# FFN hidden-block transpose: layout of the transposed halves, the DMA that fills them, its semaphore units and the merge back to fp32

A Trainium2 kernel in raw Bass, reviewed for correctness before it was run.

## The reference

~~~python
import jax, jax.numpy as jnp
from jax import lax
import numpy as np
D_MODEL = 2048
BATCH = 1
SEQ = 256
DEPTH = 2
HEAD_DIM = 64
A_Q_HEADS = D_MODEL // (2 * HEAD_DIM)
A_KV_HEADS = 2
A_WINDOW = 128
B_HEADS = D_MODEL // (2 * HEAD_DIM)
C_HEADS = D_MODEL // HEAD_DIM
C_PAIRS = ((128, 1), (512, 4), (2048, 16))
BLOCK = 128
D_FF = ((8 * D_MODEL // 3 + 255) // 256) * 256
N_EVEN = (DEPTH + 1) // 2
N_ODD = DEPTH // 2
EVEN_IN = (A_Q_HEADS + 2 * A_KV_HEADS + 3 * B_HEADS) * HEAD_DIM
EVEN_OUT = (A_Q_HEADS + B_HEADS) * HEAD_DIM
ODD_IN = 3 * C_HEADS * HEAD_DIM
ODD_OUT = C_HEADS * HEAD_DIM
RMS_EPS = 1e-6
kernel_name = 'hybrid_swa_sink_stickbreak_dilated'
def rmsnorm(x, gain):
    xf = x.astype(jnp.float32)
    y = xf * lax.rsqrt(jnp.mean(xf * xf, axis=-1, keepdims=True) + RMS_EPS)
    return (y * gain.astype(jnp.float32)).astype(x.dtype)
def alibi_slopes(n):
    return jnp.exp2(-8.0 * jnp.arange(1, n + 1, dtype=jnp.float32) / n)
def band_blocks(t):
    b, g, l, h, dh = t.shape
    nb = l // BLOCK
    tp = jnp.pad(t, ((0, 0), (0, 0), (BLOCK, 0), (0, 0), (0, 0)))
    prev = tp[:, :, :l].reshape(b, g, nb, BLOCK, h, dh)
    cur = t.reshape(b, g, nb, BLOCK, h, dh)
    return jnp.concatenate([prev, cur], axis=3)
def band_geometry(nb):
    i = jnp.arange(BLOCK)[:, None]
    j = jnp.arange(2 * BLOCK)[None, :]
    dist = i + BLOCK - j
    key_pos = jnp.arange(nb)[:, None] * BLOCK - BLOCK + jnp.arange(2 * BLOCK)[None, :]
    return dist, key_pos >= 0
def swa_sink_attention(q, k, v, sinks, slopes):
    b, s, hq, dh = q.shape
    hkv = k.shape[2]
    grp = hq // hkv
    nb = s // BLOCK
    qb = q.reshape(b, nb, BLOCK, hkv, grp, dh)
    kb = band_blocks(k[:, None])[:, 0]
    vb = band_blocks(v[:, None])[:, 0]
    sc = jnp.einsum('bnqhgd,bnkhd->bnhgqk', qb, kb).astype(jnp.float32) * dh ** -0.5
    dist, kvalid = band_geometry(nb)
    valid = (dist >= 0) & (dist < A_WINDOW) & kvalid[:, None, :]
    sc = sc - slopes.reshape(hkv, grp, 1, 1) * dist.astype(jnp.float32)
    sc = jnp.where(valid[:, None, None], sc, -jnp.inf)
    sink = sinks.astype(jnp.float32).reshape(hkv, grp)[..., None]
    m = jnp.maximum(sc.max(-1), sink)
    p = jnp.exp(sc - m[..., None])
    den = p.sum(-1) + jnp.exp(sink - m)
    o = jnp.einsum('bnhgqk,bnkhd->bnqhgd', p, vb) / jnp.moveaxis(den, -1, 2)[..., None]
    return o.reshape(b, s, hq * dh).astype(q.dtype)
def stick_breaking_attention(q, k, v):
    b, s, h, dh = q.shape
    nb = s // BLOCK
    qt = q.transpose(0, 2, 1, 3)
    kt = k.transpose(0, 2, 1, 3)
    vt = v.transpose(0, 2, 1, 3)
    key_pos = jnp.arange(s)
    def one_block(n):
        qb = lax.dynamic_slice_in_dim(qt, n * BLOCK, BLOCK, axis=2)
        z = jnp.einsum('bhqd,bhkd->bhqk', qb, kt).astype(jnp.float32) * dh ** -0.5
        q_pos = n * BLOCK + jnp.arange(BLOCK)
        causal = key_pos[None, :] < q_pos[:, None]
        log_keep = jnp.where(causal, jax.nn.log_sigmoid(-z), 0.0)
        between = lax.cumsum(log_keep, axis=3, reverse=True) - log_keep
        w = jnp.where(causal, jnp.exp(jax.nn.log_sigmoid(z) + between), 0.0)
        return jnp.einsum('bhqk,bhkd->bhqd', w, vt)
    o = lax.map(one_block, jnp.arange(nb))
    return o.transpose(1, 0, 3, 2, 4).reshape(b, s, h * dh).astype(q.dtype)
def dilated_branch(q, k, v, slopes, window, dilation):
    b, s, h, dh = q.shape
    l = s // dilation
    lp = -(-l // BLOCK) * BLOCK
    nb = lp // BLOCK
    def by_residue(t):
        t = t.reshape(b, l, dilation, h, dh).transpose(0, 2, 1, 3, 4)
        return jnp.pad(t, ((0, 0), (0, 0), (0, lp - l), (0, 0), (0, 0)))
    qb = by_residue(q).reshape(b, dilation, nb, BLOCK, h, dh)
    kb = band_blocks(by_residue(k))
    vb = band_blocks(by_residue(v))
    sc = jnp.einsum('bgnqhd,bgnkhd->bgnhqk', qb, kb).astype(jnp.float32) * dh ** -0.5
    dist, kvalid = band_geometry(nb)
    valid = (dist >= 0) & (dist <= window // dilation) & kvalid[:, None, :]
    sc = sc - slopes[:, None, None] * (dist * dilation).astype(jnp.float32)
    sc = jnp.where(valid[:, None], sc, -jnp.inf)
    m = sc.max(-1)
    p = jnp.exp(sc - m[..., None])
    den = p.sum(-1)
    num = jnp.einsum('bgnhqk,bgnkhd->bgnqhd', p, vb)
    def back(t):
        t = t.reshape((b, dilation, lp) + t.shape[4:])[:, :, :l]
        t = jnp.moveaxis(t, 1, 2)
        return t.reshape((b, s) + t.shape[3:])
    return back(num), back(jnp.moveaxis(m, -1, 3)), back(jnp.moveaxis(den, -1, 3))
def dilated_mixture(q, k, v, slopes):
    b, s, h, dh = q.shape
    branches = [dilated_branch(q, k, v, slopes, w, d) for (w, d) in C_PAIRS]
    m_all = jnp.stack([br[1] for br in branches])
    wts = jnp.exp(m_all - m_all.max(0))
    num = wts[0][..., None] * branches[0][0]
    den = wts[0] * branches[0][2]
    for idx in range(1, len(branches)):
        num = num + wts[idx][..., None] * branches[idx][0]
        den = den + wts[idx] * branches[idx][2]
    out = num / den[..., None]
    return out.reshape(b, s, h * dh).astype(q.dtype)
def swiglu(h, w_gate, w_up, w_down):
    return (jax.nn.silu(h @ w_gate) * (h @ w_up)) @ w_down
def setup_inputs(seed: int = 0) -> dict:
    key = jax.random.key(seed)
    ks = jax.random.split(key, 15)
    def normal(k, shape, scale):
        return jax.random.normal(k, shape, jnp.float32) * scale
    out_scale = (2.0 * DEPTH) ** -0.5
    return {
        'x': normal(ks[0], (BATCH, SEQ, D_MODEL), 1.0),
        'attn_norm': 1.0 + normal(ks[1], (DEPTH, D_MODEL), 0.1),
        'ffn_norm': 1.0 + normal(ks[2], (DEPTH, D_MODEL), 0.1),
        'even_w_in': normal(ks[3], (N_EVEN, D_MODEL, EVEN_IN), D_MODEL ** -0.5),
        'even_q_norm': 1.0 + normal(ks[4], (N_EVEN, HEAD_DIM), 0.1),
        'even_k_norm': 1.0 + normal(ks[5], (N_EVEN, HEAD_DIM), 0.1),
        'even_sinks': normal(ks[6], (N_EVEN, A_Q_HEADS), 0.5),
        'even_w_out': normal(ks[7], (N_EVEN, EVEN_OUT, D_MODEL), EVEN_OUT ** -0.5 * out_scale),
        'odd_w_in': normal(ks[8], (N_ODD, D_MODEL, ODD_IN), D_MODEL ** -0.5),
        'odd_q_norm': 1.0 + normal(ks[9], (N_ODD, HEAD_DIM), 0.1),
        'odd_k_norm': 1.0 + normal(ks[10], (N_ODD, HEAD_DIM), 0.1),
        'odd_w_out': normal(ks[11], (N_ODD, ODD_OUT, D_MODEL), ODD_OUT ** -0.5 * out_scale),
        'ffn_w_gate': normal(ks[12], (DEPTH, D_MODEL, D_FF), D_MODEL ** -0.5),
        'ffn_w_up': normal(ks[13], (DEPTH, D_MODEL, D_FF), D_MODEL ** -0.5),
        'ffn_w_down': normal(ks[14], (DEPTH, D_FF, D_MODEL), D_FF ** -0.5 * out_scale),
    }
def reference(x, attn_norm, ffn_norm, even_w_in, even_q_norm, even_k_norm, even_sinks,
              even_w_out, odd_w_in, odd_q_norm, odd_k_norm, odd_w_out,
              ffn_w_gate, ffn_w_up, ffn_w_down):
    b, s, _ = x.shape
    slopes_a = alibi_slopes(A_Q_HEADS)
    slopes_c = alibi_slopes(C_HEADS)
    split_even = (A_Q_HEADS * HEAD_DIM,
                  (A_Q_HEADS + A_KV_HEADS) * HEAD_DIM,
                  (A_Q_HEADS + 2 * A_KV_HEADS) * HEAD_DIM,
                  (A_Q_HEADS + 2 * A_KV_HEADS + B_HEADS) * HEAD_DIM,
                  (A_Q_HEADS + 2 * A_KV_HEADS + 2 * B_HEADS) * HEAD_DIM)
    for i in range(DEPTH):
        j = i // 2
        h = rmsnorm(x, attn_norm[i])
        if i % 2 == 0:
            proj = h @ even_w_in[j]
            qa, ka, va, qb, kb, vb = jnp.split(proj, split_even, axis=-1)
            qa = rmsnorm(qa.reshape(b, s, A_Q_HEADS, HEAD_DIM), even_q_norm[j])
            ka = rmsnorm(ka.reshape(b, s, A_KV_HEADS, HEAD_DIM), even_k_norm[j])
            va = va.reshape(b, s, A_KV_HEADS, HEAD_DIM)
            oa = swa_sink_attention(qa, ka, va, even_sinks[j], slopes_a)
            ob = stick_breaking_attention(qb.reshape(b, s, B_HEADS, HEAD_DIM),
                                          kb.reshape(b, s, B_HEADS, HEAD_DIM),
                                          vb.reshape(b, s, B_HEADS, HEAD_DIM))
            mixed = jnp.concatenate([oa, ob], axis=-1) @ even_w_out[j]
        else:
            proj = h @ odd_w_in[j]
            qc, kc, vc = jnp.split(proj, 3, axis=-1)
            qc = rmsnorm(qc.reshape(b, s, C_HEADS, HEAD_DIM), odd_q_norm[j])
            kc = rmsnorm(kc.reshape(b, s, C_HEADS, HEAD_DIM), odd_k_norm[j])
            vc = vc.reshape(b, s, C_HEADS, HEAD_DIM)
            mixed = dilated_mixture(qc, kc, vc, slopes_c) @ odd_w_out[j]
        x = x + mixed
        h = rmsnorm(x, ffn_norm[i])
        x = x + swiglu(h, ffn_w_gate[i], ffn_w_up[i], ffn_w_down[i])
    return x
_drawn_inputs = setup_inputs
def setup_inputs(seed=0):
    import zlib
    import numpy as np
    out = dict(_drawn_inputs(seed))
    spreads = {}
    factors = {'even_q_norm': 6.21,
     'even_k_norm': 5.646,
     'even_sinks': 23.683,
     'odd_q_norm': 4.162,
     'odd_k_norm': 4.096}
    for name, (base, spread) in spreads.items():
        noise = np.random.default_rng([zlib.crc32(name.encode()), seed]).standard_normal(out[name].shape)
        drawn = base * np.exp(spread * noise) if base else spread * noise
        out[name] = __import__('jax').numpy.asarray(drawn.astype(out[name].dtype))
    for name, factor in factors.items():
        out[name] = (out[name] * factor).astype(out[name].dtype)
    return out
~~~

## The kernel before

This version passed the check below.

Parts that the change does not touch are left out, as marked.

~~~python
from contextlib import ExitStack, contextmanager
import numpy as np
import concourse.bass as bass
from concourse import mybir
F32 = mybir.dt.float32
F32R = mybir.dt.float32r
U16 = mybir.dt.uint16
ALU = mybir.AluOpType
ACT = mybir.ActivationFunctionType
AX_X = mybir.AxisListType.X
P = 128
HD = 64
GROUP = 8
NB = 512
CHUNK = 4 * NB
HALF = CHUNK // 2
RAW = 4
SPLIT = 4
AHEAD = 3
EPS = 1e-6
NEG = -1e30
S384 = 3 * P
BODY = ("seven", "eight", "eight", "seven", "eight", "eight", "eight", "eight")
PARTS = {"seven": ("two", "one", "sums_a", "sums_b"), "eight": ("pair", "pair")}
KINDS = tuple(kind for of in BODY for kind in PARTS[of])
FIRST_K = 4
SEVENS = tuple((FIRST_K + i) % len(BODY) for i, of in enumerate(BODY) if of == "seven")
# ... lines 28 to 33 left out
PAIRS = GROUP // 2
VISITS_A = ((4, (), (0, 1)), (12, (0,), (2, 3)), (20, (1, 2), (4, 5)), (28, (3, 4), (6, 7)), (36, (5, 6), ()), (38, (7,), ()))
CHAINS_A = ((4, 9), (8, 13), (12, 17), (16, 21), (20, 25), (24, 29), (28, 33), (31, 36))
VISITS_B = ((40, 44, 47, 51, 54, 58, 62, 66, 70, 73, 76), (0, 1, 2, 3, None, 4, 5, 6, 7), 2)
TURN_A = (7, 9, 11, 13, 15, 17, 19, 20)
class Count:
    def __init__(self):
        self.c, self.per, self.i = 0, 0, None
    def past(self, n):
        return self.i is not None or self.c >= n
    def value(self, more=0, unit=1):
        at = (self.c + more) * unit
        return at if self.i is None else self.i * (self.per * unit) + at
    def slot(self, ring, more=0):
        assert self.per % ring == 0
        return (self.c + more) % ring
    def turn(self, ring, more=0, plus=0, unit=1):
        at = ((self.c + more) // ring + plus) * unit
        return at if self.i is None else self.i * (self.per // ring * unit) + at
class Counts:
    def __init__(self):
# ... lines 55 to 71 left out
        self.pair = Count()
        self.hT = Count()
        self.kt = Count()
        self.sets = [Count(), Count()]
    @contextmanager
    def loop(self, eng, rounds, sets=(0, 0), **per):
        known = {"half": self.half, "chunk": self.chunk, "made": self.made, "raw": self.raw, "up": self.up,
                 "sums": self.sums, "mix": self.mix, "direct": self.direct, "norm": self.norm, "qkT": self.qkT, "pair": self.pair,
                 "hT": self.hT, "kt": self.kt}
        every = [(v, per.get(k, 0)) for k, v in known.items()] + list(zip(self.sets, sets))
        start = [v.c for v, _ in every]
# ... lines 83 to 89 left out
def steps_at(slots, k):
    at, pairs, lag = slots
    visit, later = [], []
    for i, t in enumerate(at):
        qk, mid, pv = (pairs[v] if 0 <= v < len(pairs) else None for v in (i, i - 1, i - lag))
        gone = sum(v is not None for v in pairs[:max(i - lag, 0)])
        if t == k:
            visit = [("mid", mid, gone), ("pv", pv, gone), ("qk", qk, gone), ("hi", pv, gone)]
# ... lines 98 to 106 left out
def chain_steps(j, t, at, merge):
    return [(what, j, 0, 0) for what, k in (("score", at), ("scale", at + 1), ("words", at + 2),
                                            ("merge low", merge), ("merge high", merge + 1)) if k == t]
def steps_a(t):
# ... lines 111 to 153 left out
def decoder_kernel(nc, widths, x_in, attn_norm, ffn_norm, even_w_in, even_q_norm, even_k_norm, even_sinks,
                   even_w_out, odd_w_in, odd_q_norm, odd_k_norm, odd_w_out, w_gate, w_up, w_down,
                   consts, bias_in, out):
    _, SEQ, D = x_in.shape
    FF = w_gate.shape[2]
    MT = SEQ // P
    KT = D // P
    JB = D // NB
    XQ = 3
    FB = FF // NB
    FK = FF // P
    NA = even_sinks.shape[1]
    NC = D // HD
    CG = NC // GROUP
    assert MT == 2 and KT == 16 and JB == 4 and NA == 2 * GROUP and FF % NB == 0
    AQ, AK = NA * HD, 2 * HD
    OFF, at = {}, 0
    for name, width in widths.items():
        OFF[name] = at
        at += width
    BIG = ("b_keep", "b_mask", "tri", "ones")
    CONSTS = len(widths) - 1 - len(BIG) + 8 + 1
    EXTRA = len(KINDS) - 2 * len(BODY)
    HALVES = 4 + 8 * 8 + 2 * 4 * 8 + 3 * CG * 8 + 2 * (2 * FB * 8 + (FB - 2) * EXTRA + FK * 2)
    BQ = AQ + 2 * AK
    with ExitStack() as ctx:
        def sb(name, shape, dt, stack=ctx):
            return stack.enter_context(nc.sbuf_tensor(name, shape, dt))
        def sem(name):
            return ctx.enter_context(nc.semaphore(name))
        sb("to_2k", [P, 480], F32)
        raw = sb("raw", [P, RAW, CHUNK], F32)
        w_hi = sb("w_hi", [P, SPLIT, HALF], F32R)
        w_lo = sb("w_lo", [P, SPLIT, HALF], F32R)
        xT_hi = sb("xT_hi", [P, KT, SEQ], F32R)
        xT_lo = sb("xT_lo", [P, KT, SEQ], F32R)
        x = sb("x", [P, MT, D], F32)
        with ExitStack() as s0:
            sums = sb("sums", [P, 4, NB], F32, s0)
        with ExitStack() as s1:
            stage_hi = sb("stage_hi", [P, 4, SEQ], F32R, s1)
            stage_lo = sb("stage_lo", [P, 4, SEQ], F32R, s1)
            hT = sb("hT", [P, FK, SEQ], F32, s1)
            silu_g = sb("silu_g", [P, MT, NB], F32, s1)
            hid = sb("hid", [P, MT, NB], F32, s1)
            words = sb("words", [P, 2, MT, NB], U16, s1)
            wordsT = sb("wordsT", [P, 2, 4, SEQ], U16, s1)
            form_hi = sb("form_hi", [P, len(SEVENS), 4, P], F32R, s1)
            form_lo = sb("form_lo", [P, len(SEVENS), 4, P], F32R, s1)
        shared = words[:, :, :, :].rearrange("p w m n -> p (w m n)").bitcast(F32).rearrange("p (m n) -> p m n", n=NB)
        xs_sum = sums[:, 0:2, :].rearrange("p f (t s) -> p f t s", t=2)
        forms = sums[:, 2:4, :].rearrange("p f (c q) -> p f c q", q=P)
        oT_hi = sb("oT_hi", [P, KT, SEQ], F32R)
        oT_lo = sb("oT_lo", [P, KT, SEQ], F32R)
        q_nat = sb("q_nat", [P, MT, NB], F32)
        k_nat = sb("k_nat", [P, MT, NB], F32)
        v_nat = sb("v_nat", [P, MT, NB], F32)
        qT = sb("qT", [P, 4, SEQ], F32)
        kT = sb("kT", [P, 4, SEQ], F32)
        sq = sb("sq", [P, MT, NB], F32)
        n_words = sq[:, :, :].rearrange("p m n -> p (m n)").bitcast(U16).rearrange("p (w m n) -> p w m n", w=2, m=MT)
        k_words = k_nat[:, :, :].rearrange("p m n -> p (m n)").bitcast(U16).rearrange("p (w m n) -> p w m n", w=2, m=MT)
        s_buf = sb("s_buf", [P, 2, S384], F32)
        p_buf = sb("p_buf", [P, 2, S384], F32)
        t_buf = sb("t_buf", [P, 2, S384], F32)
        with ExitStack() as s3:
            p_words = sb("p_words", [P, 2, 2, 2, S384], U16, s3)
        t_hi = sb("t_hi", [P, 2, S384], F32R)
        t_lo = sb("t_lo", [P, 2, S384], F32R)
        p_wordsT = sb("p_wordsT", [P, 2, 2, 2, S384], U16)
        bias = sb("bias", [P, 2, 2, S384], F32)
        t_two = sb("t_two", [P, 2, S384], F32)
        tri_r = sb("tri_r", [P, P], F32R)
        n_wordsT = sb("n_wordsT", [P, 2, MT, 4, P], U16)
        q_wordsT = q_nat[:, :, :].rearrange("p m n -> p (m n)").bitcast(U16).rearrange(
            "p (w m t q) -> p w m t q", w=2, m=MT, t=4)
        x_wordsT = (n_wordsT[:, :, :, :, :], q_wordsT)
        c = {n: sb(n, [P, w], F32) for n, w in widths.items()}
        ident = c["ident"]
        gains = sb("gains", [P, 2 * 2 * KT], F32)
        qk_gain = sb("qk_gain", [P, 4], F32)
        sinks = sb("sinks", [P, NA], F32)
        sumsq = sb("sumsq", [P, MT, JB], F32)
        msq = sb("msq", [P, MT], F32)
        rstd = sb("rstd", [P, MT], F32)
        hsum = sb("hsum", [P, MT * GROUP], F32)
# ... lines 240 to 245 left out
        acc_all = ctx.enter_context(nc.psum_tensor("acc", [P, 4, NB], F32))
        acc = [acc_all[:, i, :] for i in range(4)]
        work_all = ctx.enter_context(nc.psum_tensor("work", [P, 4, NB], F32))
# ... lines 249 to 305 left out
        p_turned = [sem(f"p_turned{i}") for i in range(2)]
        wordsT_loaded = sem("wordsT_loaded")
        hT_ready = sem("hT_ready")
        shi_ready = sem("shi_ready")
# ... lines 310 to 362 left out
        TURNS_B = ((19, (31, 32), 35, q_nat, qT, NA // 2), (32, (38, 39), None, k_nat, kT, NA // 2),
                   (41, (53, 54), 55, q_nat, qT, NA // 2 + PAIRS), (49, (56, 57), None, k_nat, kT, NA // 2 + PAIRS))
        def walk(eng, e):
# ... lines 366 to 368 left out
            def half(hi="plain", lo="plain", **what):
                e.half(hi=hi, lo=lo, **what)
                n.half.c += 1
            def evacuate(dst, acc_set, pairs=0):
                e.evacuate(dst, acc_set, pairs)
                n.sets[acc_set].c += 1
# ... lines 375 to 905 left out
        def _(act):
            def split(kind="plain"):
# ... lines 908 to 913 left out
                elif kind in ("plain", "pair", "two"):
                    act.wait_ge(raw_loaded[r // 2], n.raw.turn(2 * RAW, plus=1, unit=16))
                if kind in ("pair", "two"):
                    act.wait_ge(up_loaded[n.up.slot(2 * RAW) // 2], n.up.turn(2 * RAW, plus=1, unit=16))
                if kind in ("sums_a", "sums_b"):
                    act.wait_ge(sums_made, n.sums.value(unit=3))
                if n.made.past(SPLIT):
                    act.wait_ge(half_used, n.made.value(1 - SPLIT))
# ... lines 922 to 924 left out
            def begin():
# ... lines 926 to 931 left out
                act.wait_ge(gains_ready, 1)
            def evacuate(dst, acc_set, pairs):
                n = e.n
                act.wait_ge(half_used, n.half.value())
                act.wait_ge(rstd_ready, n.rms.value())
                if dst is v_nat:
                    act.wait_ge(o_done, n.pair.value(pairs))
                elif n.turn.c:
                    act.wait_ge(n_split, n.turn.c)
# ... lines 941 to 947 left out
            def nat_merge(dst, w, turn, scored):
                if w == 0:
                    act.wait_ge(n_turned, 16 * turn)
                    act.wait_ge(s_done, scored)
                whole = dst[:, :, :].rearrange("p t s -> p (t s)").bitcast(U16).rearrange(
                    "p (t m q w) -> p t m q w", t=4, m=MT, w=2)
                for m in range(MT):
                    last = act.activation(whole[:, :, m, :, w], n_wordsT[:, w, m, :, :], ACT.Copy)
                last.then_inc(n_merged, 1)
            def x_merge(j, turn):
# ... lines 958 to 960 left out
                if j >= 2:
                    act.wait_ge(xT_ready, n.xT.value(-1))
                whole = (qT, kT)[b][:, :, :].rearrange("p t s -> p (t s)").bitcast(U16).rearrange(
                    "p (t m q w) -> p t m q w", t=4, m=MT, w=2)
                for m in range(MT):
                    last = act.activation(whole[:, :, m, :, 0], x_wordsT[b][:, 0, m, :, :], ACT.Copy)
                last.then_inc(x_merged, 1)
            def x_take(gain, j, turn):
# ... lines 969 to 991 left out
            def first_tiles():
                act.wait_ge(xT_done, 1)
                for kt in range(2):
                    last = act.activation(xT_hi[:, kt, :], xT_banks(0, None)[0][:, kt * SEQ:(kt + 1) * SEQ],
                                          ACT.Copy, scale=gains[:, kt:kt + 1])
                last.then_inc(xhi_ready, 1)
            def xT_high(gain, j, needs, pair):
                act.wait_ge(xT_done, e.n.on_pe.value(1))
                for t in range(0 if e.n.xT.c else 2, 4):
                    kt = 4 * j + t
                    last = act.activation(xT_hi[:, kt, :],
                                          xT_banks(j, pair)[t // 2][:, (t % 2) * SEQ:(t % 2 + 1) * SEQ],
                                          ACT.Copy, scale=gains[:, gain * KT + kt:gain * KT + kt + 1])
                    if t % 2:
# ... lines 1006 to 1031 left out
            def attend(what, j, gone, kind, kt0, slope, kv, scored=None):
# ... lines 1033 to 1036 left out
                if what == "hi":
                    act.wait_ge(o_done, pair)
                    if two:
                        act.wait_ge(s_done, n.pair.value(scored))
                    dst = oT_hi[:, bass.ds(kt0 + j, 1), :].rearrange("p a (m q) -> p (a m) q", m=MT)
                    act.activation(dst, out_banks(j), ACT.Copy).then_inc(ohi_ready, 1)
                soft = pair if kv is not None else pair - NA // 2
                if what in ("merge low", "merge high"):
                    b, w = (soft - 1) % 2, int(what == "merge high")
                    if w == 0:
                        act.wait_ge(p_turned[b], 16 * ((soft + 1) // 2))
                        act.wait_ge(o_done, n.pair.value(max(j - 1, 0)))
                    whole = (t_two if two and j % 2 else t_buf)[:, :, :].rearrange("p h k -> p (h k)").bitcast(U16).rearrange("p (n w) -> p n w", w=2)
                    act.activation(whole[:, :, w], p_wordsT[:, b, w, :, :].rearrange("p h k -> p (h k)"),
                                   ACT.Copy).then_inc(pt_merged, 1)
                if (what, kind) == ("rest", "stick"):
# ... lines 1053 to 1071 left out
                    last.then_inc(p_made, 1)
                if (what, kind) == ("qk", "stick"):
                    act.wait_ge(s_done, pair)
                    act.wait_ge(mid_ready, before)
                    k = pair - NA // 2
                    act.activation(s_buf[:, :, :], score_banks(j), ACT.Abs).then_inc(abs_ready, 1)
                    act.wait_ge(abs_ready, k)
                    act.activation(s_buf[:, :, :], s_buf[:, :, :], ACT.Exp, scale=-1.0).then_inc(exp_ready, 1)
                    act.wait_ge(exp_ready, k)
                    act.activation(s_buf[:, :, :], s_buf[:, :, :], ACT.Ln, bias=1.0).then_inc(log_ready, 1)
            def gate(acc_set, banks):
                n = e.n
                act.wait_ge(half_used, n.half.value())
                act.wait_ge(rstd_ready, n.rms.value())
                if n.sets[1].past(1):
                    act.wait_ge(acc_free[1], n.sets[1].value())
                for m in range(MT):
                    last = act.activation(silu_g[:, m, :], banks[m][:, :], ACT.Silu, scale=rstd[:, m:m + 1])
                last.then_inc(acc_free[acc_set], 1)
            def x_forms(k):
                if k == 4:
                    act.wait_ge(form_made, 3 * e.n.ffn.value())
                    act.activation(form_hi[:, :, :, :], forms, ACT.Copy).then_inc(fhi_ready, 1)
            def direct_out(i):
                n = e.n
                if i == 0:
                    act.wait_ge(words_ready, n.hT.value(1))
                    act.wait_ge(acc_free[1], n.sets[1].value())
                    act.wait_ge(half_used, n.half.value(-1))
                    act.activation(silu_g[:, 0, :], work[0][:, :], ACT.Copy).then_inc(direct_free, 1)
                    act.activation(hid[:, 0, :], work[2][:, :], ACT.Copy)
                if i == 1:
                    act.wait_ge(half_used, n.half.value(1))
                    act.activation(silu_g[:, 1, :], work[1][:, :], ACT.Copy).then_inc(direct_free, 2)
                if i == 2:
                    act.activation(hid[:, 1, :], work[3][:, :], ACT.Copy).then_inc(direct_free, 1)
            def mix(i):
                n = e.n
                if i == 0:
                    act.wait_ge(wordsT_loaded, n.hT.value(unit=4 * 16))
                    act.wait_ge(half_used, n.half.value(-1))
                    act.activation(shared[:, 0, :], one_g, ACT.Copy).then_inc(one_out, 1)
                if i in (2, 4):
                    m = i // 2 - 1
                    act.wait_ge(mixed, n.mix.value(unit=MT) + m + 1)
                    act.activation(silu_g[:, m, :], silu_g[:, m, :], ACT.Silu, scale=rstd[:, m:m + 1]).then_inc(gated, 1)
                if i == 7:
                    n.mix.c += 1
            def hidden_turn():
                n = e.n
                act.wait_ge(words_ready, n.hT.value(1))
                act.nop(nofuse=True)
                for w in range(2):
                    for m in range(MT):
                        act.dma_start_transpose(wordsT[:, w, :, m * P:(m + 1) * P],
                                                words[:, w, m, :]).then_inc(wordsT_loaded, 16)
            def stage(kt, t):
                n = e.n
                act.wait_ge(hT_ready, n.hT.value())
                if n.kt.past(4):
                    act.wait_ge(half_used, n.half.value(-4))
                act.activation(stage_hi[:, t, :], hT[:, bass.ds(kt, 1), :].rearrange("p a b -> p (a b)"),
                               ACT.Copy).then_inc(shi_ready, 1)
            e = Steps(begin=begin, first_tiles=first_tiles, second_high=lambda: xT_high(0, 1, None, None),
                      first_split=lambda k: split(), half=lambda hi, **w: split(hi), x_forms=x_forms,
                      direct_out=direct_out, mix=mix, evacuate=evacuate,
                      evacuate_kv=evacuate_kv, xT=xT_high, squares=squares, qkT=qkT, attend=attend,
                      x_merge=x_merge, x_take=x_take, gate=gate, hidden_turn=hidden_turn, stage=stage, nat_merge=nat_merge, nat_scale=nat_scale)
            walk(act, e)
        @block.vector
        def _(dve):
            def split(kind="plain"):
                n = e.n
                if n.made.i is None and n.made.c >= HALVES:
                    return
                s, r = n.made.slot(SPLIT), n.raw.slot(2 * RAW)
                dve.wait_ge(hi_ready, n.made.value(1))
                out, src = split_views(kind, s, r)
                dve.tensor_tensor(w_lo[:, s, 0:out], src, w_hi[:, s, 0:out].bitcast(F32), ALU.subtract).then_inc(lo_ready, 1)
                split_over(n, kind)
            def make_sums(step, f, more):
                n = e.n
                assert (n.raw.c + more) % 2 == 0
                chunk = raw[:, n.raw.slot(2 * RAW, more) // 2, :].rearrange("p (b n) -> p b n", n=NB)
                if step == 0:
                    dve.wait_ge(lo_ready, n.made.value((-7, -3)[f]))
                    dve.wait_ge(flo_ready, n.ffn.value())
                    dve.wait_ge(raw_loaded[n.raw.slot(2 * RAW, more) // 2], n.raw.turn(2 * RAW, more, plus=1, unit=16))
                    dve.wait_ge(up_loaded[n.up.slot(2 * RAW, more) // 2], n.up.turn(2 * RAW, more, plus=1, unit=16))
                    dve.tensor_tensor(sums[:, 2:4, :], chunk[:, 1:3, :],
                                      chunk[:, 0:1, :].broadcast_to([P, 2, NB]), ALU.add).then_inc(sums_made, 1)
                else:
                    dve.wait_ge(sums_made, n.sums.value(unit=3) + step)
                    out, a, b = ((1, sums[:, 2, :], chunk[:, 2, :]), (0, sums[:, 1, :], chunk[:, 3, :]))[step - 1]
                    dve.tensor_tensor(sums[:, out, :], a, b, ALU.add).then_inc(sums_made, 1)
            def x_forms(k):
# ... lines 1168 to 1175 left out
                if k == 1:
                    dve.wait_ge(x_summed, done)
                    dve.tensor_tensor(forms[:, :, 1, :], xs_sum[:, :, 0, P:SEQ], xs_sum[:, :, 1, P:SEQ], ALU.subtract)
                    dve.tensor_tensor(forms[:, :, 2, :], xs_sum[:, :, 0, 0:P], xs_sum[:, :, 0, P:SEQ],
                                      ALU.subtract).then_inc(form_made, 1)
                if k == 2:
                    dve.wait_ge(form_made, 3 * done - 2)
                    dve.tensor_tensor(forms[:, :, 3, :], forms[:, :, 2, :], xs_sum[:, :, 1, P:SEQ], ALU.add).then_inc(form_made, 1)
                    dve.wait_ge(form_made, 3 * done - 1)
                    dve.tensor_tensor(forms[:, :, 0, :], xs_sum[:, :, 1, 0:P], forms[:, :, 3, :], ALU.subtract).then_inc(form_made, 1)
# ... lines 1186 to 1188 left out
            def mix(i):
                n = e.n
                made, t = n.mix.value(unit=2), n.mix.value(unit=MT)
                if i == 1:
                    dve.wait_ge(half_used, n.half.value(-i - 1))
                    dve.wait_ge(direct_free, n.direct.value(unit=4))
                    dve.wait_ge(one_out, n.mix.value(1))
                    dve.tensor_tensor(shared[:, 0, :], shared[:, 0, :], six, ALU.subtract).then_inc(mix_made, 1)
# ... lines 1197 to 1227 left out
            def nat_words(src, plain):
# ... lines 1229 to 1232 left out
                if n.turn.c:
                    dve.wait_ge(n_turned, 16 * n.turn.c)
                pairs = src[:, :, :].rearrange("p m n -> p (m n)").bitcast(U16).rearrange("p (n w) -> p n w", w=2)
                for w in range(2):
                    last = dve.tensor_copy(n_words[:, w, :, :].rearrange("p m n -> p (m n)"), pairs[:, :, w])
                last.then_inc(n_split, 1)
            def first_tiles():
                dve.wait_ge(xhi_ready, 1)
                for kt in range(2):
                    last = dve.scalar_tensor_tensor(
                        out=xT_lo[:, kt, :], in0=xT_banks(0, None)[0][:, kt * SEQ:(kt + 1) * SEQ],
                        scalar=gains[:, kt:kt + 1], in1=xT_hi[:, kt, :].bitcast(F32), op0=ALU.mult, op1=ALU.subtract)
                last.then_inc(first_lo, 1)
            def key_merge(dst, w, turn, scored):
                if w == 0:
                    dve.wait_ge(n_turned, 16 * turn)
                    dve.wait_ge(s_done, scored)
                whole = dst[:, :, :].rearrange("p t s -> p (t s)").bitcast(U16).rearrange(
                    "p (t m q w) -> p t m q w", t=4, m=MT, w=2)
                for m in range(MT):
                    last = dve.tensor_copy(whole[:, :, m, :, w], n_wordsT[:, w, m, :, :])
                last.then_inc(n_merged, 1)
            def x_words(j):
# ... lines 1256 to 1260 left out
                if n.x_turn.c >= 2:
                    dve.wait_ge(x_turned[b], 16 * (n.x_turn.c // 2))
                pairs = x[:, :, j * NB:(j + 1) * NB].bitcast(U16).rearrange("p m (n w) -> p m n w", w=2)
                for w in range(2):
                    last = dve.tensor_copy((n_words, k_words)[b][:, w, :, :], pairs[:, :, :, w])
                last.then_inc(x_split, 1)
            def x_merge(j, turn):
                n, b = e.n, (turn - 1) % 2
                dve.wait_ge(x_turned[b], 16 * ((turn + 1) // 2))
                dve.wait_ge(s_done, n.pair.value())
                whole = (qT, kT)[b][:, :, :].rearrange("p t s -> p (t s)").bitcast(U16).rearrange(
                    "p (t m q w) -> p t m q w", t=4, m=MT, w=2)
                for m in range(MT):
                    last = dve.tensor_copy(whole[:, :, m, :, 1], x_wordsT[b][:, 1, m, :, :])
                last.then_inc(x_merged, 1)
            def x_take(gain, j, turn):
                b = (turn - 1) % 2
                for t in range(4):
                    kt = 4 * j + t
                    if t % 2 == 0:
                        dve.wait_ge(xhi_ready, e.n.xT.value(unit=2) + t // 2 + 1)
                    last = dve.scalar_tensor_tensor(
                        out=xT_lo[:, kt, :], in0=(qT, kT)[b][:, t, :],
# ... lines 1284 to 1286 left out
            def xT_low(gain, j, needs, pair):
                for t in range(0 if e.n.xT.c else 2, 4):
                    kt = 4 * j + t
                    if t % 2 == 0:
                        dve.wait_ge(xhi_ready, e.n.xT.value(unit=2) + t // 2 + 1)
                    last = dve.scalar_tensor_tensor(
                        out=xT_lo[:, kt, :], in0=xT_banks(j, pair)[t // 2][:, (t % 2) * SEQ:(t % 2 + 1) * SEQ],
                        scalar=gains[:, gain * KT + kt:gain * KT + kt + 1], in1=xT_hi[:, kt, :].bitcast(F32),
                        op0=ALU.mult, op1=ALU.subtract)
# ... lines 1296 to 1321 left out
            def attend(what, j, gone, kind, kt0, slope, kv, scored=None):
# ... lines 1323 to 1325 left out
                if what == "lo":
                    dve.wait_ge(ohi_ready, pair)
                    at = bass.ds(kt0 + j, 1)
                    halves = "p a (m q) -> p (a m) q"
                    banks = out_banks(j)
# ... lines 1331 to 1360 left out
                if (what, kind) == ("scale", "soft"):
# ... lines 1362 to 1371 left out
                    last.then_inc(mid_ready, 1)
                if what == "words":
                    at = (soft - 1) % 2
                    dve.wait_ge(mid_ready, pair)
                    if soft > 2:
                        dve.wait_ge(p_turned[at], 16 * ((soft - 1) // 2))
                    parts = p_buf[:, :, :].rearrange("p h k -> p (h k)").bitcast(U16).rearrange("p (n w) -> p n w", w=2)
                    for w in range(2):
                        last = dve.tensor_copy(p_words[:, at, w, :, :].rearrange("p h k -> p (h k)"), parts[:, :, w])
# ... lines 1381 to 1394 left out
            def partial(banks, j):
                n = e.n
                dve.wait_ge(half_used, n.half.value())
                dve.wait_ge(sumsq_ready, n.rms.value(unit=JB))
                for m in range(MT):
                    xs = x[:, m, j * NB:(j + 1) * NB]
# ... lines 1401 to 1405 left out
                dve.wait_ge(half_used, n.half.value())
                for s in range(2):
                    dve.wait_ge(acc_free[s], n.sets[s].value())
                for m in range(MT):
                    xs = x[:, m, j * NB:(j + 1) * NB]
                    last = dve.tensor_tensor(xs, banks[m][:, :], xs, ALU.add)
                last.then_inc(x_ready, 1)
            def down_residual(j, behind):
                n = e.n
                final = n.x.c >= 3 * JB
                halves = n.x.c // (2 * JB) * 2 + j // 2
                dve.wait_ge(sumsq_ready, n.rms.value(unit=JB))
                for m in range(MT):
                    at = MT * (j % 2) + m
                    if at < 2 * MT - 1:
                        dve.wait_ge(sums_done, halves * (2 * MT - 1) + at + 1)
                    else:
                        dve.wait_ge(half_used, n.half.value(-behind))
                    xs = x[:, m, j * NB:(j + 1) * NB]
                    last = dve.tensor_tensor(xs, down_bank[j][m][:, :], xs, ALU.add)
                    if final:
                        last.then_inc(result_ready, 1)
                if not final:
                    last.then_inc(x_ready, 1)
            def up(acc_set, banks):
                n = e.n
                dve.wait_ge(half_used, n.half.value())
                dve.wait_ge(acc_free[0], n.sets[0].value())
                if n.hT.past(1):
                    dve.wait_ge(words_ready, n.hT.value())
                for m in range(MT):
                    last = dve.scalar_tensor_tensor(out=hid[:, m, :], in0=banks[m][:, :],
                                                    scalar=rstd[:, m:m + 1], in1=silu_g[:, m, :],
                                                    op0=ALU.mult, op1=ALU.mult)
                last.then_inc(acc_free[acc_set], 1)
            def hidden_words():
                n = e.n
                dve.wait_ge(acc_free[1], n.sets[1].value())
                if n.hT.past(1):
                    dve.wait_ge(wordsT_loaded, n.hT.value(unit=4 * 16))
                pairs = hid[:, :, :].rearrange("p m n -> p (m n)").bitcast(U16).rearrange("p (n w) -> p n w", w=2)
                for w in range(2):
                    last = dve.tensor_copy(words[:, w, :, :].rearrange("p m n -> p (m n)"), pairs[:, :, w])
                last.then_inc(words_ready, 1)
            def hidden(j):
                n = e.n
                dve.wait_ge(wordsT_loaded, n.hT.value(1, unit=4 * 16))
                pairs = hT[:, bass.ds(j * 4, 4), :].rearrange("p a q -> p (a q)").bitcast(U16)
                for w in range(2):
                    last = dve.tensor_copy(pairs.rearrange("p (n w) -> p n w", w=2)[:, :, w],
                                           wordsT[:, w, :, :].rearrange("p a q -> p (a q)"))
                last.then_inc(hT_ready, 1)
            def stage(kt, t):
                dve.wait_ge(shi_ready, e.n.kt.value(1))
                dve.tensor_tensor(stage_lo[:, t, :], hT[:, bass.ds(kt, 1), :].rearrange("p a b -> p (a b)"),
                                  stage_hi[:, t, :].bitcast(F32), ALU.subtract).then_inc(slo_ready, 1)
            e = Steps(begin=begin, first_tiles=first_tiles, second_turn=lambda: xT_low(0, 1, None, None),
                      first_split=first_split, half=lambda lo, **w: split(lo), x_forms=x_forms,
                      sums=make_sums, mix=mix, evacuate_kv=evacuate_kv, xT=xT_low,
                      rms=rms, norm_a=norm_a, norm_b=norm_b, attend=attend, partial=partial,
                      residual=residual, down_residual=down_residual, up=up, hidden_words=hidden_words,
                      hidden=hidden, stage=stage, nat_words=nat_words, key_merge=key_merge,
                      x_words=x_words, x_merge=x_merge, x_take=x_take)
            walk(dve, e)
        @block.tensor
        def _(pe):
            scored_soft = Count()
            def keep_busy(times):
                for _ in range(times):
                    pe.matmul(acc[0][:, 0:P], q_nat[:, 0, 0:P], q_nat[:, 0, P:2 * P], start=True, stop=True)
            def begin():
                pe.wait_ge(zeros_made, 1)
                keep_busy(11)
                pe.wait_ge(gain_loaded, 16 * 3)
                pe.transpose(work[3][:, 0:4 * KT], s_buf[0:4 * KT, 0, 0:P],
                             ident[0:4 * KT, 0:4 * KT]).then_inc(gainT_done, 1)
            def three(out_ps, x_hi, x_lo, wh, wl, start, stop):
                pe.matmul(out_ps, x_hi, wh, start=start, stop=False)
                pe.matmul(out_ps, x_hi, wl, start=False, stop=False)
                return pe.matmul(out_ps, x_lo, wh, start=False, stop=stop)
            def seven_part(part, f, layer):
                n = e.n
                s = n.half.slot(SPLIT)
                a, b = 2 * SEVENS[f], 2 * SEVENS[f] + 1
                xs = [[(xT_hi[:, kt, m * P:(m + 1) * P], xT_lo[:, kt, m * P:(m + 1) * P]) for kt in (a, b)] for m in range(MT)]
                fs = [(form_hi[:, f, i, :], form_lo[:, f, i, :]) for i in range(4)]
                wh, wl = ([w[:, s, i * NB:(i + 1) * NB] for i in range(2)] for w in (w_hi, w_lo))
                first, last = f == 0, f == len(SEVENS) - 1
                pe.wait_ge(lo_ready, n.half.value(1))
                if part == 0:
# ... lines 1496 to 1509 left out
            def eight_half(kt, start, stop, direct_stop, held, first_sets):
# ... lines 1511 to 1515 left out
                for w in (1, 0):
                    wh, wl = (t[:, s, w * NB:(w + 1) * NB] for t in (w_hi, w_lo))
                    for m in range(MT):
                        if held and (w, m) != (0, 0):
                            pe.wait_ge(direct_free, n.direct.value(unit=4) - {(1, 0): 3, (1, 1): 1, (0, 1): 0}[w, m])
                        rows = slice(m * P, (m + 1) * P)
                        last = three(work[2 - 2 * w + m], xT_hi[:, kt, rows], xT_lo[:, kt, rows], wh, wl, start,
# ... lines 1523 to 1561 left out
            def four_by_two(src, banks, tiles=4):
                for t in range(tiles):
                    for m in range(MT):
                        at = (t % 2) * SEQ + m * P
                        last = pe.transpose(banks[t // 2][:, at:at + P], src(m, t), ident[:, :])
                return last
# ... lines 1568 to 1590 left out
            def attend(what, j, gone, kind, kt0, slope, kv, scored=None):
# ... lines 1592 to 1615 left out
                if (what, kind) == ("mid", "stick"):
# ... lines 1617 to 1624 left out
                    for b in range(2):
                        last = pe.matmul(banks[:, b, P:SEQ], c["ones"][:, :], t_buf[:, b, SEQ:S384], start=False,
                                         stop=True, skip_group_check=True)
                    last.then_inc(mid_done, 1)
# ... lines 1629 to 1662 left out
_INS = ['x', 'attn_norm', 'ffn_norm', 'even_w_in', 'even_q_norm', 'even_k_norm', 'even_sinks', 'even_w_out',
        'odd_w_in', 'odd_q_norm', 'odd_k_norm', 'odd_w_out', 'ffn_w_gate', 'ffn_w_up', 'ffn_w_down']
def kernel(**inputs):
# ... lines 1666 to 1672 left out
    for name, a in [(name, inputs[name]) for name in _INS] + [('consts', consts), ('bias', bias)]:
        a = _np.ascontiguousarray(a)
        arrays[f"in_{name}_dram"] = a
        args.append(nc.dram_tensor(f"in_{name}_dram", a.shape, _mybir.dt.from_np(a.dtype), kind="ExternalInput").ap())
    args.append(nc.dram_tensor("out_0_dram", inputs['x'].shape, _mybir.dt.float32, kind="ExternalOutput").ap())
# ... lines 1678 to 1681 left out
~~~

## The change

The hidden block of each FFN round is split into low and high 16-bit words, transposed by DMA on the Activation queue, and merged back into fp32 in `hT`. The change issues one transpose over all 2048 columns of `words` instead of four transposes of 512 columns. `wordsT` becomes `[P, 2, MT, 4, P]`, so the destination is one contiguous run of 128-column blocks. Waits on `wordsT_loaded` count 16 per round instead of 64, and the vector merge reorders the axes as it reads.

~~~diff
--- before.py
+++ after.py
@@ -196,9 +196,9 @@
             hT = sb("hT", [P, FK, SEQ], F32, s1)
             silu_g = sb("silu_g", [P, MT, NB], F32, s1)
             hid = sb("hid", [P, MT, NB], F32, s1)
             words = sb("words", [P, 2, MT, NB], U16, s1)
-            wordsT = sb("wordsT", [P, 2, 4, SEQ], U16, s1)
+            wordsT = sb("wordsT", [P, 2, MT, 4, P], U16, s1)
             form_hi = sb("form_hi", [P, len(SEVENS), 4, P], F32R, s1)
             form_lo = sb("form_lo", [P, len(SEVENS), 4, P], F32R, s1)
         shared = words[:, :, :, :].rearrange("p w m n -> p (w m n)").bitcast(F32).rearrange("p (m n) -> p m n", n=NB)
         xs_sum = sums[:, 0:2, :].rearrange("p f (t s) -> p f t s", t=2)
@@ -1107,9 +1107,9 @@
                     act.activation(hid[:, 1, :], work[3][:, :], ACT.Copy).then_inc(direct_free, 1)
             def mix(i):
                 n = e.n
                 if i == 0:
-                    act.wait_ge(wordsT_loaded, n.hT.value(unit=4 * 16))
+                    act.wait_ge(wordsT_loaded, n.hT.value(unit=16))
                     act.wait_ge(half_used, n.half.value(-1))
                     act.activation(shared[:, 0, :], one_g, ACT.Copy).then_inc(one_out, 1)
                 if i in (2, 4):
                     m = i // 2 - 1
@@ -1120,12 +1120,10 @@
             def hidden_turn():
                 n = e.n
                 act.wait_ge(words_ready, n.hT.value(1))
                 act.nop(nofuse=True)
-                for w in range(2):
-                    for m in range(MT):
-                        act.dma_start_transpose(wordsT[:, w, :, m * P:(m + 1) * P],
-                                                words[:, w, m, :]).then_inc(wordsT_loaded, 16)
+                act.dma_start_transpose(wordsT[:, :, :, :, :].rearrange("p w m t q -> p (w m t) q"),
+                                        words[:, :, :, :].rearrange("p w m n -> p (w m n)")).then_inc(wordsT_loaded, 16)
             def stage(kt, t):
                 n = e.n
                 act.wait_ge(hT_ready, n.hT.value())
                 if n.kt.past(4):
@@ -1441,20 +1439,20 @@
             def hidden_words():
                 n = e.n
                 dve.wait_ge(acc_free[1], n.sets[1].value())
                 if n.hT.past(1):
-                    dve.wait_ge(wordsT_loaded, n.hT.value(unit=4 * 16))
+                    dve.wait_ge(wordsT_loaded, n.hT.value(unit=16))
                 pairs = hid[:, :, :].rearrange("p m n -> p (m n)").bitcast(U16).rearrange("p (n w) -> p n w", w=2)
                 for w in range(2):
                     last = dve.tensor_copy(words[:, w, :, :].rearrange("p m n -> p (m n)"), pairs[:, :, w])
                 last.then_inc(words_ready, 1)
             def hidden(j):
                 n = e.n
-                dve.wait_ge(wordsT_loaded, n.hT.value(1, unit=4 * 16))
-                pairs = hT[:, bass.ds(j * 4, 4), :].rearrange("p a q -> p (a q)").bitcast(U16)
+                dve.wait_ge(wordsT_loaded, n.hT.value(1, unit=16))
+                whole = hT[:, bass.ds(j * 4, 4), :].rearrange("p a q -> p (a q)").bitcast(U16).rearrange(
+                    "p (a m q w) -> p a m q w", a=4, m=MT, w=2)
                 for w in range(2):
-                    last = dve.tensor_copy(pairs.rearrange("p (n w) -> p n w", w=2)[:, :, w],
-                                           wordsT[:, w, :, :].rearrange("p a q -> p (a q)"))
+                    last = dve.tensor_copy(whole[:, :, :, :, w], wordsT[:, w, :, :, :].rearrange("p m a q -> p a m q"))
                 last.then_inc(hT_ready, 1)
             def stage(kt, t):
                 dve.wait_ge(shi_ready, e.n.kt.value(1))
                 dve.tensor_tensor(stage_lo[:, t, :], hT[:, bass.ds(kt, 1), :].rearrange("p a b -> p (a b)"),
~~~

## The check

The check is the build for the chip, then a run in the instruction-level simulator with its race detector on. The run must end, and the outputs must be finite and agree with the reference within bounds. The ways it can end:

A. it passes
B. a data race: two accesses to the same memory (SBUF, PSUM or DRAM) that nothing orders, a PSUM bank conflict among them
C. a semaphore race: a wait that different increments can meet, or an increment or clear that is not ordered with a wait and can change what the wait sees
D. deadlock or hang: instructions wait on each other for ever, whether the build finds the cycle, the simulator stops, or the run times out
E. NaN or inf turns up in an output or on the way
F. wrong values: finite, but they differ from the reference by more than the check allows
G. a read of memory that was never written or still holds another tile's data, or an access out of bounds
H. the build refuses the kernel: no space, an operand or instruction that the hardware rules do not allow, or a check of the builder such as low-precision accumulation
I. the chip stops the program with an error

## The review, before the run

**Transpose indexing (highest risk).** The source is `words` viewed as `p (w m n)`, which is 2·2·512 = 2048 columns. The destination is `wordsT` viewed as `p (w m t) q`, which is 16 blocks of 128.
- Block index w·8 + m·4 + t starts at column w·1024 + m·512 + t·128.
- Element (w, m, n = t·128 + p) therefore lands at `wordsT[p, w, m, t, q]`, with q the source partition.
- The old form put the same element at `wordsT[p, w, t, m*P+q]`. Only the order of m and t differs.
- `n_wordsT` already has the shape `[P, 2, MT, 4, P]`, and its waits use `16 * turn`. The passing kernel thus appears to turn a source of this size with one DMA.
- The elements are 2-byte, there are 128 partitions, the destination is SBUF and the issuer is ACT. This meets the transpose constraints in the Trainium skill's "DMA: Bandwidth & Descriptors".

**Merge in `hidden`.** `whole` splits 4·256·2 = 2048 u16 into a=4, m=2, q=128, w=2.
- Offset a·512 + m·256 + q·2 + w is word w of fp32 element (a, m·128 + q), the same target as the old `pairs[:, :, w]`.
- The source `wordsT[:, w].rearrange("p m a q -> p a m q")` has shape [P, 4, 2, 128] with steps 128, 512, 1. Shapes match and the t/m swap is undone here.
- Both operands have three free dimensions, within the 4-D operand layout. The output steps 512, 256, 2 collapse to one run.
- The runtime start from `bass.ds(j * 4, 4)` was already there. This copy is the only instruction form whose dimension count grows, so it deserves the least trust.

**Semaphore counts.** `hidden_turn` now adds 16 once per round.
- `hidden` waits `n.hT.value(1, unit=16)` = 16(c+1).
- `hidden_words` waits 16c.
- `mix(0)` waits `n.hT.value(unit=16)`.
- All three visible waits were converted, and `Count.value` scales both the loop term and the offset by `unit`.
- After 22 rounds (2 layers × FB = 11) the value is at most 352.
- An unconverted wait at 64 per round in an omitted part would hang. None is visible, and the DMA's consumers are exactly these three.

**One DMA in flight per semaphore.** The next `hidden_turn` waits `words_ready` at c+1. That is raised by `hidden_words`, which itself waited for 16c. No two transposes overlap on `wordsT_loaded`, so no wait can be met by the wrong increments.

**`words` reuse.** `hidden_words` writes `words` only after the previous transpose completed. `mix` writes `shared`, an alias of `words`, only after the same count. One full completion of 16 covers all 2048 columns.

**`wordsT` reuse.** The DMA for round c+1 follows `words_ready`, which the vector engine raises after the earlier `hidden` copies in its own stream. This is the same chain as before.

**Other transpose streams.** The hidden turn is still on ACT, behind the same `words_ready` wait and `nop`. Its position relative to the n, x and p turns does not change. Four DMAs on one queue became one, so there is less to overlap.

**Space and aliasing.** The old `wordsT` took 2·4·256·2 = 4096 bytes per partition, and the new one takes 2·2·4·128·2 = 4096. The `s1` addresses and their overlays on later buffers stay put.

**Uninitialised reads.** The 16 blocks fill every byte of `wordsT`, and two copies fill both halves of four rows of `hT`. `words` is fully written by the two copies in `hidden_words`.

**Numerics.** These are u16-to-u16 copies, whose values an fp32 datapath holds exactly. Results are bit-identical to before.

**PSUM.** Not touched.

Chances: A 0.93, B 0.01, C 0.01, D 0.015, E 0.005, F 0.01, G 0.005, H 0.01, I 0.005.

Forecast: A

## The result

The version passed the check. It also gave the right result on a Trainium2 chip.

## Which parts matter

Each of these was run through the same check:

- the change without its part at lines 1111 to 1111 (from `act.wait_ge(wordsT_loaded, n.hT.value(unit=4 * 16))`) of the kernel before: deadlocked ("DeadlockException: Deadlock detected! / simulate(): machine quiescent with 41 timeline(s) still parked — deadlock: /   core 0 I-12470: parked on SemWait { wait: SyncWait { sync_type: semaphore, id: 132, ant_name: Some("lo_ready"), wait_mode: sem_ge_reg, wait_value: None, wait_reg: Some("SP_tmp_277") }, receive_overhead_ns: 0 }")
- the change without its part at lines 1124 to 1127 (from `for w in range(2):`) of the kernel before: was refused by the build ("IndexError: slice (Some(0), Some(128), None) for dimension 3 is out of range [0, 4] for [128, 2, 2, 4, 128] /   line 562, in body: eights((5, 6), PARTS["seven"][:AHEAD], middle) /   line 533, in eights: extra(i)")
- the change without its part at lines 1445 to 1445 (from `dve.wait_ge(wordsT_loaded, n.hT.value(unit=4 * 16))`) of the kernel before: deadlocked ("DeadlockException: Deadlock detected! / simulate(): machine quiescent with 23 timeline(s) still parked — deadlock: /   core 0 I-12479: parked on SemWait { wait: SyncWait { sync_type: semaphore, id: 132, ant_name: Some("lo_ready"), wait_mode: sem_ge_reg, wait_value: None, wait_reg: Some("SP_tmp_322") }, receive_overhead_ns: 0 }")

## Why

The riskiest place is the pair of reorderings, because each looks right alone and only their product counts. The one transpose reads `words` as `p (w m n)`. With n = t·128 + p, its 128-column blocks run in the order w, m, t, and the destination view `p (w m t) q` counts the same way: block w·8 + m·4 + t. Word w of hidden column t·128 + p for row m·128 + q therefore lands at `wordsT[p, w, m, t, q]`. The old layout held it at `[p, w, t, m*P + q]`, so only m and t changed places.

`hidden` undoes that swap with `wordsT[:, w, :, :, :].rearrange("p m a q -> p a m q")`. The output view `whole` puts (a, m, q, w) at offset a·512 + m·256 + q·2 + w. That is word w of fp32 element m·128 + q of row a, the address the old `pairs` view reached. Without the reordering on the read, the element counts would still match, but the shapes [P, 2, 4, 128] and [P, 4, 2, 128] would differ. That slip was not run, so whether the build would refuse it, or the elements would go to wrong places for the comparison of values to catch, is not shown.

The second place is the count. One round now adds 16 to `wordsT_loaded`; it used to add four times 16. A wait left at 64 asks for four times what arrives. Two of the three waits were tested that way, and both runs deadlocked.

- **The wait in `hidden_words`.** The vector engine parks on 64c before its copies and before `last.then_inc(words_ready, 1)`. The next 16 come from `hidden_turn` on the scalar queue, which first does `act.wait_ge(words_ready, n.hT.value(1))`. Vector waits for a turn, and that turn waits for vector's later increment.
- **The wait in `mix`.** The scalar engine parks before `one_out`, with c turns counted and 16c on the semaphore against 64c asked. The turns are issued from this same in-order queue, so no later one can help. Vector's step `i == 1` waits for `one_out` and stalls.

Both messages show a wait on `lo_ready` whose register is named `SP_tmp_…`. Vector raises `lo_ready` in `split`, so this parked wait reads as a consequence; by the arithmetic above, the unmet condition is on `wordsT_loaded`, which the messages quoted do not name. The wait in `hidden`, `n.hT.value(1, unit=16)`, was not run in its old form. The same arithmetic says that it would hang.

The third place is the shape. With the four old DMAs kept over the new tile, the build refused: "slice (Some(0), Some(128), None) for dimension 3 is out of range [0, 4] for [128, 2, 2, 4, 128]". Here the five-dimensional shape protects the change, since the old slice cannot be applied silently.

Reuse in flight holds because 16 is the full count of the one DMA. `hidden_words` rewrites `words` only after 16c, and the printed writes of `mix` to the alias `shared` come after the same count. The next turn cannot start until `words_ready` rises, which comes after the 16c wait, so increments of two turns do not mix. A wait below 16 per round could have let these writes in early; that was not run.

The tile keeps its size: 2·4·256·2 and 2·2·4·128·2 are both 4096 bytes per partition.

The runs do not isolate the merge's reordering, and they do not say whether one DMA is faster than four. The reuse of `wordsT` also rests on where `hidden` stands before the next `hidden_words`, in the part of `walk` that is left out. The pass with the race detector on supports that order.

## On a chip

The Trainium skill's "DMA: Bandwidth & Descriptors" says that crossbar transposes from different descriptor streams in flight together can corrupt data silently on trn2. The code shows this transpose still issued from `act` behind the same `words_ready` wait, and the version gave the right result on a Trainium2 chip. How often it was run there is not shown.

## The review in hindsight

The forecast was right. Two steps decided it: the block index "w·8 + m·4 + t" carried through to the merge's "steps 128, 512, 1", and the list of the three waits with their new values. The runs bear out the second step: two of those waits, left at the old unit, deadlocked as the review's remark on an unconverted wait expected.

The review also kept apart what it could see from what it could not, as in "appears to turn a source of this size with one DMA" and "None is visible".

One step was a little too firm. On the reuse of `wordsT` it states that `words_ready` is raised "after the earlier `hidden` copies in its own stream". The printed code does not show where `hidden` stands relative to the next `hidden_words`. The weaker claim, that the change leaves this order alone, was enough.

## What to carry to other kernels

When several DMAs on one semaphore become one, list every wait on that semaphore on every engine and recompute it from the new increment per round; two waits left at the old unit each deadlocked here, and the messages quoted named a different semaphore. When the change also permutes a staging tile, write the element address through the producer and the consumer and check that the permutations cancel. A new tile shape can help: here the old slice ran past the new dimension 3 and was refused by the build.
